# A change to a kernel

A Trainium2 kernel in raw Bass. Each change is traced through the code before it is run; then its result is given, and at the end why.

## The inputs

From the reference program:

~~~python
D_MODEL = 1024
BATCH = 1
SEQ = 256
DEPTH = 2
HEAD_DIM = 64
N_HEADS_A = 4
N_HEADS_B = 4
N_HEADS_C = 4
N_HEADS_D = 4
N_KV_D = 2
DIFF_DIM = HEAD_DIM // 2
IDX_HEADS = 8
IDX_DIM = 64
TOPK_MAX = 256
WINDOW = 128
BLOCK = 128
D_FF = 4 * D_MODEL
D_PLE = 256
ROPE_THETA = 10000.0
EPS = 1e-6
NEG_INF = -1e30
MIX_WIDTH = (N_HEADS_A + N_HEADS_B + N_HEADS_C + N_HEADS_D) * HEAD_DIM
SPLIT_WIDTHS = (
    N_HEADS_A * HEAD_DIM, N_HEADS_A * HEAD_DIM, N_HEADS_A * HEAD_DIM,
    IDX_HEADS * IDX_DIM, IDX_DIM, IDX_HEADS,
    N_HEADS_B * HEAD_DIM, N_HEADS_B * HEAD_DIM, N_HEADS_B * HEAD_DIM,
    N_HEADS_B,
    N_HEADS_C * HEAD_DIM, N_HEADS_C * HEAD_DIM, N_HEADS_C * HEAD_DIM,
    N_HEADS_D * HEAD_DIM, N_KV_D * HEAD_DIM, N_KV_D * HEAD_DIM,
)
D_IN = sum(SPLIT_WIDTHS)
D_MIX = D_MODEL
A_DIM = D_MIX // 4
A_GROUPS = 4
A_CHUNK = 128
B_HEAD_DIM = 128
B_DIM = D_MIX // 2
B_HEADS = B_DIM // B_HEAD_DIM
B_CONV = 4
B_CHUNK = 64
C_HEAD_DIM = 64
C_QBLOCK = 128
def setup_inputs(seed=0):
    out = dict(first_inputs(seed))
    for name, value in second_inputs(seed + 1).items():
        if name != "x":
            out[name + "_2"] = value
    return out
def setup_inputs(seed=0):
    import zlib
    import numpy as np
    out = dict(_drawn_inputs(seed))
    spreads = {}
    factors = {'lambda_q2': 3.304,
     'a_ln_g_2': 25.028,
     'a_ln_b_2': 28.665,
     'a_bs_2': 7.547,
     'b_norm_g_2': 14.982}
    for name, (base, spread) in spreads.items():
        noise = np.random.default_rng([zlib.crc32(name.encode()), seed]).standard_normal(out[name].shape)
        drawn = base * np.exp(spread * noise) if base else spread * noise
        out[name] = __import__('jax').numpy.asarray(drawn.astype(out[name].dtype))
    for name, factor in factors.items():
        out[name] = (out[name] * factor).astype(out[name].dtype)
    return out
~~~

## The kernel

This version passes the check below. Parts that the changes do not touch are left out, as marked.

~~~python
import math
from contextlib import ExitStack
import numpy as np
import concourse.bass as bass
from concourse import mybir
F32 = mybir.dt.float32
F32R = mybir.dt.float32r
I32 = mybir.dt.int32
U32 = mybir.dt.uint32
ALU = mybir.AluOpType
ACT = mybir.ActivationFunctionType
AX_X = mybir.AxisListType.X
P = 128
D = 1024
S = 256
# ... lines 16 to 28 left out
D_Q, D_K, D_V, D_IN = 2892, 3148, 3276, 3404
# ... lines 30 to 62 left out
    half = HD // 2
# ... lines 64 to 104 left out
        self.sem, self.made, self.seen = sem, 0, {}
# ... lines 106 to 108 left out
def build(nc, at, n_const, const_d, w, out_d):
# ... lines 110 to 150 left out
    G = ctx.enter_context(nc.psum_tensor("G", [P, 6, 512], F32))
    T = [G[:, 4 + i, :] for i in range(2)]
# ... lines 153 to 188 left out
    PROJ = ar(0, NTB * D_IN).rearrange("p (t n) -> p t n", t=NTB)
# ... lines 190 to 197 left out
    PT = ar(o, 1024).rearrange("p (k m t) -> p k m t", k=2, m=4)
# ... lines 199 to 333 left out
    pv_done, o_ready = sig("pv_ready"), sig("o_ready")
# ... lines 335 to 448 left out
        for n, use in enumerate(TILES):
# ... lines 450 to 501 left out
    UNITS = [(kind, j, tb) for tb in range(NTB) for kind, j in (("c", 0), ("c", 1), ("d", 0), ("b", 0), ("a", 0))]
    NU = len(UNITS)
# ... lines 504 to 506 left out
    DOT_R = PT.rearrange("p k m t -> p (k m t)")
# ... lines 508 to 522 left out
    def prob_bank(u, kb):
        return G[:, 0, :] if kb == 1 and u >= NU - 2 else T[0]
# ... lines 525 to 539 left out
    def _(pe):
# ... lines 541 to 601 left out
        def cols_tile(slots, j, tb, width, bank, groups=range(4), product=product, dst=G):
            bh, bl = slot_cols_of(ring_hi, slots[0], width), slot_cols_of(ring_lo, slots[1], width)
            toks = slice(tb * P, (tb + 1) * P)
            for k in groups:
                last = product(dst[:, bank, 0:width], xTh[:, 4 * j + k, toks], xTl[:, 4 * j + k, toks], bh[:, k, :], bl[:, k, :],
                               j == 0 and k == 0, j == 1 and k == 3)
            return last
        def rows_tile(slots, m, ah, al, k0, n, tb, out, groups=range(4), product=product):
            bh, bl = slot_rows_of(ring_hi, slots[0], m), slot_rows_of(ring_lo, slots[1], m)
            toks = slice(tb * P, (tb + 1) * P)
            for q in groups:
                k, h = q // 2, q % 2
                cs = slice(h * 512, (h + 1) * 512)
                last = product(out[:, h, :], ah[:, k0 + k, toks], al[:, k0 + k, toks], bh[:, k, cs], bl[:, k, cs],
# ... lines 616 to 619 left out
        def lead(src, ready, part, banks_of, slots_per_half, tail, after_first=None, ahead=1):
# ... lines 621 to 665 left out
        def first_cols(src, ready, widths, by, times=1, by2=None, ahead=1):
# ... lines 667 to 742 left out
        def product_tokens(src, ready, by, tail, after_first=None):
# ... lines 744 to 750 left out
        for l in range(DEPTH):
# ... lines 752 to 767 left out
            def head_source(q, tb):
# ... lines 769 to 771 left out
                return PROJ[:, tb, col:col + P]
# ... lines 773 to 793 left out
                    for tb in range(NTB):
                        last = cols_tile(slots, j, tb, 512, b + tb)
                    last.then_inc(w_used.sem, 1)
                    if (i, j) == (2, 1) and l == 0:
                        pe.wait_ge(rows_loaded.sem, N_ROWS)
                        transposes(0, [(T[0][:, 0:N_TAPS], TAPS), (T[0][:, N_TAPS:N_TAPS + 8], ABS)])
                    if (i, j) == (2, 1):
                        pe.wait_ge(d2pe.sem, d2pe.next("pe"))
                        head_transposes(0, *QK_I[0])
                        head_transposes(1, *QK_I[1])
                    if (i, j) == (3, 0):
                        pe.wait_ge(d2pe.sem, d2pe.next("pe"))
                        head_transposes(0, *QK_I[2])
                        head_transposes(1, *QK_B[0])
                    if (i, j) == (3, 1):
                        bank_free_t(0)
                        index_dots(0)
                    if (i, j) == (4, 0):
                        pe.wait_ge(d2pe.sem, d2pe.next("pe"))
                        head_transposes(0, *QK_A[0])
                        head_transposes(1, *QK_A[1])
                        index_dots(1)
                    if (i, j) == (4, 1):
                        head_transposes(0, *QK_B[1])
                        index_dots(2)
                for tb in range(NTB):
                    chunk_made([b + tb], ("act",))
            last_cols = []
            widths = [sum(n1 - n0 for n0, n1 in pieces) for pieces in IN_CHUNKS[5:]]
            def last_columns(j, tb):
                bank = Sp[:, j // 2, :] if tb else G[:, 2 - 2 * (j // 2), :]
                width = widths[j // 2]
                bh, bl = slot_cols_of(ring_hi, last_cols[j][0], width), slot_cols_of(ring_lo, last_cols[j][1], width)
                toks = slice(tb * P, (tb + 1) * P)
                for k in range(4):
                    kk = 4 * (j % 2) + k
                    last = product(bank[:, 0:width], xTh[:, kk, toks], xTl[:, kk, toks], bh[:, k, :], bl[:, k, :], kk == 0, kk == KT - 1)
                if tb:
                    last.then_inc(w_used.sem, 1)
                elif j % 2:
                    last.then_inc(in_half.sem, 1)
            for j in range(LEAD):
                last_cols.append(weights())
                if j % 2 == 0:
                    banks_free([2 - j])
                last_columns(j, 0)
                if j % 2:
                    chunk_made([3 - j], ("act",))
            def logits(u):
                kind, j, tb = UNITS[u]
                nk = P * (tb + 1)
                out = g_map(u, nk)
                if kind == "a":
                    pe.wait_ge(mask_made.sem, NTB * l + tb + 1)
                if kind == "b" and tb == 0:
                    pe.wait_ge(d2pe.sem, d2pe.next("pe"))
                mask = MKA[:, tb, 0:nk] if kind == "a" else (MKS if kind == "d" else MKC)[:, 2 * P - nk:2 * P]
                for h in range(2):
                    pe.matmul(out[:, 2 * h:2 * h + 2, :], IDR[:, :], mask.unsqueeze(1).to_broadcast([P, 2, nk]), start=True, stop=False, skip_group_check=True)
                mp = maps(kind, j)
                if kind == "b":
                    for n, m in enumerate(ORDER):
                        h = ORDER[m]
                        for kb in range(tb + 1):
                            sums = NUP[:, 0:P] if kb == tb else NUP[:, P:2 * P]
                            pe.matmul(out[:, m, kb * P:(kb + 1) * P], LF[:, kb, h:h + 1].to_broadcast([P, P]), sums, start=False, stop=False, skip_group_check=True)
                for n, m in enumerate(ORDER):
                    p0, qb, kb, kd = mp[m][:4]
                    last = pe.matmul(out[:, m, :], QKT[p0:p0 + kd, qb, tb * P:(tb + 1) * P], QKT[p0:p0 + kd, kb, 0:nk],
                                     start=False, stop=True, skip_group_check=True)
                last.then_inc(scores.sem, 1)
            def prob_transposes(u, kb):
                if kb == 0:
                    pe.wait_ge(probs.sem, probs.next("pe"))
                bank = prob_bank(u, kb)
                transposes(0, [(bank[:, m * P:(m + 1) * P], PROBS[:, u % 2, m, kb * P:(kb + 1) * P]) for m in range(4)], act_takes=True,
                           other=kb == 1 and u >= NU - 2)
            def values(u, taken=None):
                kind, j, tb = UNITS[u]
                if taken is None:
# ... lines 874 to 887 stand in the diff
                if half:
                    pe.wait_ge(cd_ready.sem, NTB * l + tb + 1)
                else:
                    pe.wait_ge(o_ready.sem, NU * l + NU // 2 * (tb + 1))
                bank = half_bank(tb, half)
                other = half == 1
                kept = t_free[0]
                transposes(0, [(bank[:, k * P:(k + 1) * P], XN[:, tb, (4 * half + k) * P:(4 * half + k + 1) * P]) for k in range(4)], parts=True,
                           other=other)
                if other:
                    half_taken.append(t_free[0])
                    t_free[0] = kept
            half_taken = []
            out_slots = []
            def out_rows(j, tb, groups=range(4)):
                if len(out_slots) == j:
                    out_slots.append(weights())
                bh, bl = slot_rows_of(ring_hi, out_slots[j][0], 2), slot_rows_of(ring_lo, out_slots[j][1], 2)
                toks = slice(tb * P, (tb + 1) * P)
                dst = G[:, 2:4, :] if tb else Sp
                for q in groups:
                    k, h = q // 2, q % 2
                    kk = (2 * j + k + 4) % KT
                    cs = slice(h * 512, (h + 1) * 512)
                    last = product(dst[:, h, :], xTh[:, kk, toks], xTl[:, kk, toks], bh[:, k, cs], bl[:, k, cs], j == 0 and k == 0, j == 3 and k == 1)
                return last
            rotated_transposes(QK_C, 0, c_rotated)
            pe.wait_ge(idx_taken.sem, len(DOTS) * (l + 1))
            last_columns(0, 1)
            banks_free(range(4))
            bank_free_t(0)
            logits(0)
            logits(1)
            rotated_transposes(QK_D, 0, d_rotated)
            last_columns(1, 1)
            bank_free_t(1)
            for u in range(NU):
                tb = UNITS[u][2]
                prob_transposes(u, 0)
                if u == 3:
                    pe.wait_ge(c_taken[0].sem, c_taken[1])
                if u + 2 < NU:
                    logits(u + 2)
                if tb:
                    prob_transposes(u, 1)
                probs_taken = t_free[0]
                if u == 5:
                    out_rows(1, 0, range(2))
                    output_transposes(0, 0)
                    out_rows(1, 0, range(2, 4))
                if u in (6, 7):
                    out_rows(2, 0, range(2 * (u - 6), 2 * (u - 5)))
                if u == 8:
                    out_rows(3, 0, range(2))
                    output_transposes(1, 1)
                if u == 9:
                    out_rows(3, 0, range(2, 4)).then_inc(g_half.sem, 1)
                    pe.wait_ge(half_taken[1][0].sem, half_taken[1][1])
                    out_rows(0, 1, range(2))
                values(u, probs_taken)
                if u == 2:
                    pe.wait_ge(g_act.sem, G_ACT * l + 2 * IN_N - 1)
                    kept = t_free[0]
                    rotated_transposes(QK_C, 1, c_rotated, Sp[:, 0, :])
                    c_taken, t_free[0] = t_free[0], kept
                    last_columns(2, 1)
                if u == 3:
                    rotated_transposes(QK_D, 1, d_rotated)
                    output_transposes(0, 1)
                    last_columns(3, 1)
                if u == 4:
                    pe.wait_ge(g_act.sem, G_ACT * l + 2 * IN_N)
                    pe.wait_ge(half_taken[0][0].sem, half_taken[0][1])
                    out_rows(0, 0)
            made["act"] += NTB
            out_rows(0, 1, range(2, 4)).then_inc(w_used.sem, 1)
            output_transposes(1, 0)
            out_rows(1, 1).then_inc(w_used.sem, 1)
            bank_free_t(0)
            out_rows(2, 1).then_inc(w_used.sem, 1)
# ... lines 968 to 1024 left out
        def dilated_logits(u):
# ... lines 1026 to 1029 left out
            for m in ORDER:
                p0, qb, kb, kd = mp[m][:4]
                out = (T[m // 2] if u == 0 else G[:, m // 2, :])[:, (m % 2) * nk:(m % 2 + 1) * nk]
                last = pe.matmul(out, QKT2[p0:p0 + kd, qb, u * P:(u + 1) * P], QKT2[p0:p0 + kd, kb, 0:nk], start=True, stop=True)
# ... lines 1034 to 1037 left out
        def dilated_transposes(u, kb):
            if kb == 0:
                pe.wait_ge(probs.sem, probs.next("pe"))
            transposes(1, [(T[1][:, m * P:(m + 1) * P], L2[:, u, m, kb * P:(kb + 1) * P]) for m in range(4)])
        def dilated_values(u):
            bank_free_t(1)
            for m in range(4):
                vcol, head = maps("e")[m][4:]
                for kb in range(u + 1):
                    for toks in HALVES:
                        last = pe.matmul(G[toks, 2 + u, head * 64:(head + 1) * 64], PT2[:, kb, m, toks], P2[:, kb, vcol:vcol + 64],
                                         start=(kb == 0), stop=(kb == u), skip_group_check=True)
            last.then_inc(pv_done.sem, 1)
        for l in range(DEPTH):
            def chunk_dots(bank, q0):
                for i in range(8):
                    tb, h = i // 4, i % 4
                    for rows in HALVES:
                        toks = slice(tb * P + rows.start, tb * P + rows.stop)
                        last = pe.matmul(bank[rows, i * CHUNK:(i + 1) * CHUNK], CV[:, 4 + h, toks], CV[:, q0 + h, toks], start=True, stop=True,
# ... lines 1058 to 1061 left out
            for q, i in enumerate(SEQ2):
# ... lines 1063 to 1112 left out
                if i in (3, 6):
# ... lines 1114 to 1116 left out
                    for b in range(2):
                        o_ = (b + (2 if i == 3 else 0)) * 512
                        last = pe.matmul(Sp[:, b, :], ones, SQ[:, o_:o_ + 512], start=True, stop=True)
# ... lines 1120 to 1247 left out
        def route(tb, ks, low):
            toks = slice(tb * P, (tb + 1) * P)
            for k in ks:
                if low:
                    last = pe.matmul(ROUTE[:, tb, 0, :], xTl[:, k, toks], RWh[:, k, :], start=False, stop=k == KT - 1, skip_group_check=True)
                else:
                    last = pe.matmul(ROUTE[:, tb, :, :], xTh[:, k, toks], RWS[:, k, :], start=k == 0, stop=False, skip_group_check=True)
# ... lines 1255 to 1314 left out
        def expert_pe(i, first=False):
# ... lines 1316 to 1328 left out
            def down_e(hf, c0, c1):
                hi8, lo8 = (a[:, :, :].rearrange("p u n -> p (u n)") for a in (e_hi, e_lo))
                for c_ in range(c0, c1):
                    k, h, o_ = c_ // 2, c_ % 2, 512 * c_
                    if c_ == 0 or (o_ + 511) // HALF > (o_ - 1) // HALF:
                        pe.wait_ge(w_lo.sem, i * UNITS_E + (U0 + (4 + hf) * KT + (o_ + 511) // HALF + 1))
                    kk = hf * JT + k
                    last = product(Sp[:, h, :], hEh[:, kk, :], hEl[:, kk, :], hi8[:, o_:o_ + 512], lo8[:, o_:o_ + 512],
                                   kk == 0, kk == FT2 - 1)
                    if (o_ + 512) // HALF > o_ // HALF:
# ... lines 1339 to 1391 left out
    def _(act):
# ... lines 1393 to 1418 left out
        def high_evac(i, dst, bank=None):
# ... lines 1420 to 1437 left out
        def mean_square_of_product(tb, src=G):
# ... lines 1439 to 1454 left out
        def heads_evac(dst, bank=T[0]):
# ... lines 1456 to 1458 left out
        def exps(u):
            kind, j, tb = UNITS[u]
            nk = P * (tb + 1)
            act.wait_ge(maxed.sem, maxed.next("act"))
            if kind == "d":
                nc.scalar.activation(esk[:, u % 2, :], esk[:, u % 2, :], ACT.Exp)
            for m in range(4):
                last = nc.scalar.activation(PROBS[:, u % 2, m, 0:nk], g_map(u, nk)[:, m, :], ACT.Exp, scale=SCALE[kind],
                                            bias=nmx[:, u % 2, m:m + 1], accum_out=rsum[:, u % 2, m:m + 1])
            last.then_inc(probs.sem, 1)
        def scaled_evac(tb, halves=range(2)):
            for i in halves:
                n_x[i] += 1
                act.wait_ge(x_scaled[i].sem, n_x[i])
                nc.scalar.activation(xTh[:, 4 * i:4 * i + 4, tb * P:(tb + 1) * P], scaled_of(tb, i), ACT.Copy).then_inc(x_hi[i].sem, 1)
        def first_square(tb):
            act.wait_ge(x_loaded[tb].sem, 16)
            nc.scalar.activation(JUNK[:, tb, :], X[:, tb, :], ACT.Square, scale=D ** -0.5, accum_out=ssq[:, tb:tb + 1]).then_inc(s_ssq.sem, 1)
        for l in range(DEPTH):
            if l == 0:
                scaled_evac(0, [0])
                high_parts(1)
                scaled_evac(0, [1])
                high_parts(LEAD)
                first_square(0)
                scaled_evac(1)
                first_square(1)
                act.wait_ge(d2a.sem, d2a.next("act"))
                nc.scalar.activation(SN[:, :, :], KK_[:, :, :], ACT.Sin)
                nc.scalar.activation(SH[:, :, :], KK_[:, :, :], ACT.Sin, scale=0.5).then_inc(a2d.sem, 1)
            def columns_taken(i, tb, src):
                c0 = 0
                for n0, n1 in IN_CHUNKS[i]:
                    last = nc.scalar.activation(PROJ[:, tb, n0:n1], src[:, c0:c0 + n1 - n0], ACT.Copy, scale=1.0 if l else rstd[:, tb:tb + 1])
                    c0 += n1 - n0
                last.then_inc(g_act.sem, 1)
            def dots_taken(r):
                act.wait_ge(idx_s.sem, idx_s.next("act"))
                if r:
                    act.wait_ge(d2a.sem, d2a.next("act"))
                if r < 2:
                    nc.scalar.activation(DOT_R, Sp[:, :, :].rearrange("p b n -> p (b n)"), ACT.Relu).then_inc(idx_taken.sem, 1)
                else:
                    nc.scalar.activation(DOT_LAST[0], Sp[:, 0, :], ACT.Relu)
                    nc.scalar.activation(DOT_LAST[1], Sp[:, 1, :], ACT.Relu).then_inc(idx_taken.sem, 1)
            def tables():
                if l == 0:
                    act.wait_ge(c_loaded[1].sem, 16)
                nc.scalar.activation(IDR[:, :], ident, ACT.Copy)
                nc.scalar.activation(MKC[:, :], c("nm"), ACT.Copy, scale=-1.0)
                nc.scalar.activation(MKS[:, :], c("nm_slide"), ACT.Copy, scale=-1.0)
                nc.scalar.activation(NUP[:, 0:P], c("upper1")[:, 0:P], ACT.Copy, scale=-1.0 / SCALE["b"])
            for i in range(5):
                full(1)
                if i == 3:
                    heads_evac(QKT[:, 8:9, :])
                    evac(QKT[:, 9:11, :])
                if i == 4:
                    heads_evac(QKT[:, 0:2, :])
                    evac(QKT[:, 2:4, :])
                    dots_taken(1)
                full(1)
                if i == 0 and l == 0:
                    act.wait_ge(s_rstd.sem, NTB)
                for tb in range(NTB):
                    columns_taken(i, tb, G[:, 2 * (i % 2) + tb, :])
                if i == 2 and l == 0:
                    act.wait_ge(d2a.sem, d2a.next("act"))
                    nc.scalar.activation(RWh, RW[:, :, :], ACT.Copy)
                    nc.scalar.activation(lamt, lamt, ACT.Exp).then_inc(a2d.sem, 1)
                if i == 2:
                    heads_evac(QKT[:, 4:6, :])
                    evac(QKT[:, 6:8, :])
                if i == 3:
                    dots_taken(0)
                    tables()
            heads_evac(QKT[:, 11:13, :])
            met(0, LEAD)
            dots_taken(2)
            act.wait_ge(d2a.sem, d2a.next("act"))
            step(act, nc.scalar.activation(GL[:, :, :], GL[:, :, :], ACT.Abs), astep)
            step(act, nc.scalar.activation(GL[:, :, :], GL[:, :, :], ACT.Exp, scale=-1.0), astep)
            nc.scalar.activation(GL[:, :, :], GL[:, :, :], ACT.Ln, bias=c("one")).then_inc(a2d.sem, 1)
            act.wait_ge(in_half.sem, 2 * l + 1)
            columns_taken(5, 0, G[:, 2, :])
            act.wait_ge(in_half.sem, 2 * l + 2)
            columns_taken(6, 0, G[:, 0, :])
            heads_evac(QKT[:, QK_C:QK_C + 4, 0:P])
            nc.scalar.activation(warm[:, l:l + 1], c("one"), ACT.Exp)
            heads_evac(QKT[:, QK_D:QK_D + 4, 0:P])
            exps(0)
            exps(1)
# ... lines 1551 to 1556 stand in the diff
                    columns_taken(5, 1, Sp[:, 0, :])
                if 1 <= u <= 4:
                    exps(u + 1)
                if u in HIGH_AT:
                    met(1, LEAD)
                if u == 5:
                    high_evac_half(xTh[:, 0:4, 0:P])
                if u == 8:
                    high_evac(0, xTh[:, 4:8, P:2 * P], half_bank(1, 1))
                if u == 2:
                    heads_evac(QKT[:, QK_C:QK_C + 4, P:2 * P], Sp[:, 0, :])
# ... lines 1568 to 1575 stand in the diff
            def mixed(tb):
                mean_square_of_product(tb, G if tb else Sp)
                if tb == 0:
                    high_evac_half(xTh[:, 0:4, P:2 * P])
                    met(0, 1)
            normed_in(4, mixed)
            n_up = n_use["act"]
            def hidden_side(ch):
                for m in range(2):
                    if m == 0:
                        act.wait_ge(h_full.sem, N_HT * l + ch - 1)
                    else:
                        act.wait_ge(w_used.sem, n_up + 2 * (ch + 1))
                    src = (G[:, 2 * m:2 * m + 2, :] if ch % 2 == 0 else Sp[:, :, :] if m else G[:, 4:6, :])[:, :, S:2 * S]
                    nc.scalar.activation(HBT[:, ch % 2, 2 * m:2 * m + 2, :], src, ACT.Copy).then_inc(h_side.sem, 1)
            def hidden_high(ch):
                for m in range(2):
                    act.wait_ge(h_made.sem, 2 * (N_HT * l + ch - 2) + m + 1)
                    nc.scalar.activation(hTh[:, 4 * ch + 2 * m:4 * ch + 2 * m + 2, :], HBT[:, ch % 2, 2 * m:2 * m + 2, :], ACT.Copy).then_inc(h_hi.sem, 1)
            for ch in range(9):
                if ch < 2:
                    full(2)
                    b = 2 * (ch % 2)
                    nc.scalar.activation(HB[:, ch % 2, :, :], G[:, b:b + 2, :], ACT.Relu).then_inc(g_act.sem, 1)
                if ch > 2:
                    hidden_side(ch - 1)
                if 2 <= ch < 8:
                    met(1)
                if ch in (1, 2):
                    for j in range(2):
                        high_evac(j, hTh[:, 4 * ch - 4 + 2 * j:4 * ch - 2 + 2 * j, :])
                if ch > 2:
                    hidden_high(ch - 1)
                if 2 <= ch < 8:
                    met(1)
            met(1)
            high_evac(0, PLETh[:, :, :])
            met(15, 0)
            mean_square_of_product(0)
            met(0, 1)
            block_evac(0)
            met(0, 2)
            mean_square_of_product(1)
            act.wait_ge(pe2a.sem, pe2a.next("act"))
            nc.scalar.activation(PLR[:, 0, :], Sp[:, :, :].rearrange("p b n -> p (b n)"), ACT.Copy).then_inc(a2pe.sem, 1)
            met(1, 3)
            act.wait_ge(w_used.sem, n_use["act"])
            nc.scalar.activation(PLR[:, 1, :], Sp[:, :, :].rearrange("p b n -> p (b n)"), ACT.Copy).then_inc(a2d.sem, 1)
            met(0, 4)
            block_evac(1)
            def gate(tb):
                block_sum(tb)
                nc.scalar.activation(XN[:, tb, :], G[:, 2 * tb:2 * tb + 2, :].rearrange("p b n -> p (b n)"), ACT.Sigmoid).then_inc(g_act.sem, 1)
                if tb == 0 and l + 1 < DEPTH:
                    met(0, 1)
            if l + 1 < DEPTH:
                normed_in(4, gate)
            else:
                met(4, 0)
                gate(0)
                met(0, 2)
                block_evac(0)
                gate(1)
                met(0)
        for l in range(DEPTH):
            met(0, LEAD)
            block_evac(1)
            def norms(o_):
                act.wait_ge(pe2a.sem, pe2a.next("act"))
                sq = SQ[:, o_:o_ + 1024]
                step(act, nc.scalar.activation(sq, Sp[:, :, :].rearrange("p b n -> p (b n)"), ACT.Ln, bias=c("eps")), astep)
                nc.scalar.activation(sq, sq, ACT.Exp, scale=-0.5).then_inc(a2d.sem, 1)
            def conv_silu(g):
                act.wait_ge(d2a.sem, d2a.next("act"))
                cv = CV[:, 4 * g:4 * g + 4, :]
                step(act, nc.scalar.activation(cv, cv, ACT.Silu), astep)
                if g < 2:
                    nc.scalar.activation(SQ[:, 1024 * g:1024 * (g + 1)], cv.rearrange("p b s -> p (b s)"), ACT.Square).then_inc(a2pe.sem, 1)
            def dilated_exps(u):
                act.wait_ge(maxed.sem, maxed.next("act"))
# ... lines 1656 to 1668 left out
            for q, i in enumerate(SEQ2):
# ... lines 1670 to 1679 left out
                if i in (0, 4):
                    for tb in range(NTB):
                        o_ = A2 if i == 0 else Z2
                        last = nc.scalar.activation(P2[:, tb, o_:o_ + 512], G[:, b + tb, :], ACT.Gelu_apprx_tanh if i == 0 else ACT.Silu)
# ... lines 1684 to 1686 left out
                else:
                    o_ = BA2 + (n0 - 2560)
                    nc.scalar.activation(P2[:, 1, o_:o_ + n1 - n0], G[:, b + 1, 0:n1 - n0], ACT.Copy).then_inc(g_act.sem, 1)
# ... lines 1690 to 1828 left out
    def _(dve):
# ... lines 1830 to 1856 left out
        def low_evac(i, dst, high, bank=None):
# ... lines 1858 to 1872 left out
        def block_evac(tb):
            for i in range(2):
                ks, toks = slice(4 * i, 4 * i + 4), slice(tb * P, (tb + 1) * P)
                low_evac(i, xTl[:, ks, toks], xTh[:, ks, toks])
# ... lines 1877 to 1891 left out
        def g_tokens(tb, src=G):
            return src[:, 2 * tb:2 * tb + 2, :].rearrange("p b n -> p (b n)")
        def normed_product(tb, gain, src=G):
# ... lines 1895 to 1924 left out
        def gained(tb):
# ... lines 1926 to 1929 left out
            for i in range(2):
                ks, toks = slice(4 * i, 4 * i + 4), slice(tb * P, (tb + 1) * P)
                n_x[i] += 1
                dve.wait_ge(x_hi[i].sem, n_x[i])
                v.tensor_tensor(xTl[:, ks, toks], scaled_of(tb, i), xTh[:, ks, toks].bitcast(F32), ALU.subtract).then_inc(x_taken[i].sem, 1)
# ... lines 1935 to 1969 left out
        for l in range(DEPTH):
# ... lines 1971 to 1981 left out
            def rotate(col, heads, s=None):
                for tb in range(NTB):
                    do(rope(PROJ[:, tb, col:col + heads * 64], RCOS[:, tb, :], RSIN[:, tb, :], heads, 64, ROPE_A, ROPE_B), s if tb else None)
            def add_dots(r, s=None):
                tb, h0, n = DOTS[r]
                sc = NMA[:, tb, 0:P * (tb + 1)]
                dve.wait_ge(idx_taken.sem, len(DOTS) * l + r + 1)
                for h in range(h0, h0 + n):
                    d = dot_map(DOT_R, tb, h) if r < 2 else DOT_LAST[h % 2][:, h // 2 % 2 * 256:][:, 0:256]
                    if h == 0:
                        do(v.tensor_scalar(sc, d, iws[:, tb, 0:1], None, ALU.mult))
                    else:
                        do(v.scalar_tensor_tensor(sc, d, iws[:, tb, h:h + 1], sc, ALU.mult, ALU.add), s if h == h0 + n - 1 else None)
            def choose(tb, first, last):
                nk = P * (tb + 1)
                sc = NMA[:, tb, 0:nk]
                nm = c("nm")[:, 2 * P - nk:2 * P]
                if first == 0:
                    do(v.tensor_tensor(sc, sc, nm, ALU.subtract))
                for _ in range(first, last):
                    do(v.max(top8, sc))
                    do(v.match_replace(sc, top8, sc, TAKEN))
                if last == N_CHOOSE:
                    do(v.tensor_scalar(sc, sc, TAKEN, -BIG, ALU.not_equal, ALU.mult))
                    do(v.tensor_tensor(MKA[:, tb, 0:nk], sc, nm, ALU.subtract), mask_made)
            for i in range(5):
                met(1)
                if i == 1 and l == 0:
                    lambda_sums()
                if i == 2 and l == 0:
                    t0()
                    do(v.tensor_copy(COLS[:, :], T[0][:, 0:N_TAPS + 8]), t_taken[0])
                if i == 4:
                    add_dots(0, d2a)
                met(1)
                dve.wait_ge(g_act.sem, l * G_ACT + 2 * (i + 1))
                if i == 0:
                    rotate(A_IQ, 8, d2pe)
                if i == 1:
                    rotate(A_IK, 1)
                    do(v.tensor_scalar(iws, PROJ[:, :, A_IW:A_IW + 8], IDX_HEADS ** -0.5 * HD ** -0.5, None, ALU.mult))
                    for tb in range(NTB):
                        do(v.tensor_copy(IKD[:, 0, tb, :].rearrange("p (r d) -> p r d", r=2),
                                         PROJ[:, tb, A_IK:A_IK + 64].unsqueeze(1).to_broadcast([P, 2, 64])), d2pe if tb else None)
                if i == 2:
                    rotate(A_Q, 8, d2pe)
                if i == 3 and l == 0:
                    parameters()
                    dve.wait_ge(c_loaded[1].sem, 16)
            add_dots(1, d2a)
            met(0, LEAD)
            do(v.tensor_tensor(LF[:, :, :], PROJ[:, :, B_F:B_F + 4], p_bf[:, lsl].unsqueeze(1).to_broadcast([P, NTB, 4]), ALU.add))
            do(v.tensor_copy(GL[:, :, :], LF[:, :, :]), d2a)
            do(v.tensor_copy(nsink.rearrange("p (i j) -> p i j", i=2), p_sink[:, lsl].rearrange("p (j i) -> p i j", i=2)))
            choose(0, 0, N_CHOOSE)
            do(v.tensor_scalar(NUP[:, P:2 * P], c("upper1")[:, 0:P], -1.0 / SCALE["b"], 1.0 / SCALE["b"], ALU.mult, ALU.add))
            dve.wait_ge(a2d.sem, a2d.next("dve"))
            do(v.scalar_tensor_tensor(LF[:, :, :], LF[:, :, :], 0.0, GL[:, :, :], ALU.min, ALU.subtract), d2pe)
            def maxima(u):
                kind, j, tb = UNITS[u]
                li = u % 2
                dve.wait_ge(scores.sem, scores.next("dve"))
                do(v.tensor_reduce(nmx[:, li, :], g_map(u, P * (tb + 1)), AX_X, ALU.max, negate=True))
                if kind == "d":
                    do(v.scalar_tensor_tensor(nmx[:, li, :], nmx[:, li, :], SCALE[kind], nsink, ALU.mult, ALU.min))
                    do(v.tensor_tensor(esk[:, li, :], nmx[:, li, :], nsink, ALU.subtract), maxed)
                else:
                    do(v.tensor_scalar(nmx[:, li, :], nmx[:, li, :], SCALE[kind], None, ALU.mult), maxed)
            def weigh(u):
                kind, j, tb = UNITS[u]
                li = u % 2
                dve.wait_ge(probs.sem, probs.next("dve"))
                if kind == "d":
                    do(v.tensor_tensor(rsum[:, li, :], rsum[:, li, :], esk[:, li, :], ALU.add))
                do(v.reciprocal(rinv[:, li, :] if kind == "c" else rinv[:, li, :].rearrange("p (j i) -> p i j", i=2),
                                rsum[:, li, :] if kind == "c" else rsum[:, li, :].rearrange("p (i j) -> p i j", i=2)))
                if kind == "c":
                    do(v.tensor_scalar(rinv[:, li, 2:4], rinv[:, li, 2:4], lamt[:, l:l + 1], None, ALU.mult))
            def out(u):
                kind, j, tb = UNITS[u]
                li = u % 2
                n = 2 if kind == "c" else 4
                dve.wait_ge(pv_done.sem, pv_done.next("dve"))
                o0 = O_COL[kind] + 128 * j
# ... lines 2066 to 2072 stand in the diff
                    do(v.tensor_tensor(both, src, weights_, ALU.mult))
                    do(v.tensor_tensor(dst, both[:, 0:2, :], both[:, 2:4, :], ALU.add), o_ready)
                else:
                    do(v.tensor_tensor(dst, src, weights_, ALU.mult), o_ready)
            def sublayer_squares(tb):
                oc = XN[:, tb, 512:768]
                cs = slice(4 * tb, 4 * tb + 4)
                do(v.tensor_tensor(SQC, oc, oc, ALU.mult))
                do(v.tensor_reduce(ms8[:, cs], SQC.rearrange("p (h n) -> p h n", h=4), AX_X, ALU.add))
                do(v.tensor_scalar(ms8[:, cs], ms8[:, cs], 1.0 / HD, EPS, ALU.mult, ALU.add), d2p)
            def sublayer_norm(tb):
                dve.wait_ge(p2d.sem, p2d.next("dve"))
                oh = XN[:, tb, 512:768].rearrange("p (h d) -> p h d", h=4)
                do(v.tensor_tensor(oh, oh, r8[:, 4 * tb:4 * tb + 4].unsqueeze(2).to_broadcast([P, 4, 64]), ALU.mult))
                do(v.tensor_tensor(oh, oh, p_sub[:, l, :].unsqueeze(1).to_broadcast([P, 4, 64]), ALU.mult), cd_ready)
            def low_evac_half(half, tb):
                ks, toks = slice(4 * half, 4 * half + 4), slice(tb * P, (tb + 1) * P)
                low_evac(0, xTl[:, ks, toks], xTh[:, ks, toks], half_bank(tb, half))
            def between(u):
                if u in (1, 6):
                    sublayer_squares(u // 5)
                if u in (2, 7):
                    sublayer_norm(u // 5)
                if u == 3:
                    low_evac_half(1, 0)
                if u in LOW_AT:
                    met(1, LEAD)
                if u < len(CHOOSE_AT) and CHOOSE_AT[u]:
                    choose(1, sum(CHOOSE_AT[:u]), sum(CHOOSE_AT[:u + 1]))
            maxima(0)
            maxima(1)
            add_dots(2)
            weigh(0)
            for u in range(NU):
                if u + 2 < NU:
                    maxima(u + 2)
                if u < 5:
                    out(u)
                if u + 1 < NU:
                    weigh(u + 1)
                if u == 5:
                    low_evac_half(0, 0)
                if u == 8:
                    low_evac_half(1, 1)
                if u in LOW_MID:
                    met(1, LEAD)
                if u in LOW_HALVES:
                    low_half(LOW_HALVES.index(u))
                    n_use["dve"] += LOW_HALVES.index(u)
                if u >= 5:
                    out(u)
                between(u)
            normed_in(4, lambda tb: normed_product(tb, VEC[:, 0, :], G if tb else Sp), VEC[:, 1, :], lambda: low_evac_half(0, 1))
            def hidden_sums(ch):
                for m in range(2):
                    dve.wait_ge(h_side.sem, 2 * (N_HT * l + ch - 2) + m + 1)
                    src = (G[:, 2 * m:2 * m + 2, :] if ch % 2 == 0 else Sp[:, :, :] if m else G[:, 4:6, :])[:, :, 0:S]
                    hb = HBT[:, ch % 2, 2 * m:2 * m + 2, :]
                    do(v.tensor_tensor(hb, src, hb, ALU.add), h_added)
                    do(v.scalar_tensor_tensor(hb, hb, 0.0, hb, ALU.max, ALU.mult), h_made)
            def hidden_low(ch):
                for m in range(2):
                    dve.wait_ge(h_hi.sem, 2 * (N_HT * l + ch - 2) + m + 1)
                    ks = slice(4 * ch + 2 * m, 4 * ch + 2 * m + 2)
                    v.tensor_tensor(hTl[:, ks, :], HBT[:, ch % 2, 2 * m:2 * m + 2, :], hTh[:, ks, :].bitcast(F32), ALU.subtract).then_inc(h_lo.sem, 1)
            for ch in range(9):
                if ch < 2:
                    met(2)
                    dve.wait_ge(g_act.sem, l * G_ACT + 2 * IN_N + ch + 1)
                    do(v.tensor_tensor(HB[:, ch % 2, :, :], HB[:, ch % 2, :, :], HB[:, ch % 2, :, :], ALU.mult), hb_ready)
                if ch > 2:
                    hidden_sums(ch - 1)
                if 2 <= ch < 8:
                    met(1)
                if ch in (1, 2):
                    for j in range(2):
                        ks = slice(4 * ch - 4 + 2 * j, 4 * ch - 2 + 2 * j)
                        low_evac(j, hTl[:, ks, :], hTh[:, ks, :])
                if ch > 2:
                    hidden_low(ch - 1)
# ... lines 2153 to 2227 left out
        for l in range(DEPTH):
# ... lines 2229 to 2282 left out
            for q, i in enumerate(SEQ2):
# ... lines 2284 to 2307 left out
                elif i >= 5:
                    o_ = BA2 + (n0 - 2560)
                    do(v.tensor_copy(P2[:, 0, o_:o_ + n1 - n0], G[:, b, 0:n1 - n0]), g_dve)
# ... lines 2311 to 2597 left out
    def _(pool):
        g = nc.gpsimd
        def load(dst, src, s=loaded):
# ... lines 2601 to 2621 left out
        def asked(dst, src, n, s_in=d2p, s_out=p2d):
# ... lines 2623 to 2641 left out
        for l in range(DEPTH):
# ... lines 2643 to 2646 left out
            def rotated(col, heads, width, tb, s=None):
                cos, sin = (RCOS32, RSIN32) if width == 32 else (RCOS, RSIN)
                n = heads * width
                rope(PROJ[:, tb, col:col + n], cos[:, tb, :], sin[:, tb, :], heads, width, XN[:, 1, 0:n], XN[:, 1, 256:256 + n], s)
            def sliding(tb):
                rotated(D_Q, 4, 64, tb)
                rotated(D_K, 2, 64, tb)
                for q, col in enumerate((D_K, D_K + 64)):
                    last = g.tensor_copy(IKD[:, 1 + q, tb, :].rearrange("p (r d) -> p r d", r=2),
                                         PROJ[:, tb, col:col + 64].unsqueeze(1).to_broadcast([P, 2, 64]))
# ... lines 2657 to 2749 left out
~~~

## The check

Each version is built for the chip and then run in the instruction-level simulator with its race detector on. The run must end, and the outputs must be finite and agree with the reference within bounds. A version can fail by a data race, a semaphore race, a deadlock, NaN or inf, wrong values, a read of memory that it has not written, or a refusal by the build. The simulator fills memory that was never written with NaN and refuses most reads of bytes that still belong to an earlier tile. The race detector takes semaphore waits and drains, with what follows from them, as order. Queue order serves between TensorE's matmuls and transposes, except in the row-tile case below; on another engine it does not order a compute instruction's write after an earlier compute instruction's read, whatever the distance. It also counts as data races, when nothing orders them, two engines on one PSUM bank and 32-partition quadrant, reads included; two matmuls from different row tiles of one tiling mode into one bank and quadrant; and two Pool instructions in which different Q7 cores both read or both write the same 16 partitions, the cores being counted from each operand's start partition. A wait on an engine's compute instruction covers its earlier compute instructions. Most reads of SBUF or PSUM bytes last written under another tensor's name are refused, padding included.

## Change 1, to the kernel above

~~~diff
--- before.py
+++ after.py
@@ -874,14 +874,15 @@
                     bank_free_t(0)
                 else:
                     pe.wait_ge(taken[0].sem, taken[1])
-                if u:
-                    pe.wait_ge(o_ready.sem, NU * l + u)
+                if u > 1:
+                    pe.wait_ge(o_ready.sem, NU * l + u - 1)
                 mp = maps(kind, j)
+                half = T[1][:, u % 2 * 256:u % 2 * 256 + 256]
                 for m in range(4):
                     vcol, o_ = mp[m][4:]
                     for kb in range(tb + 1):
                         for toks in HALVES:
-                            last = pe.matmul(T[1][toks, o_ * 64:(o_ + 1) * 64], PT[:, kb, m, toks], PROJ[:, kb, vcol:vcol + 64],
+                            last = pe.matmul(half[toks, o_ * 64:(o_ + 1) * 64], PT[:, kb, m, toks], PROJ[:, kb, vcol:vcol + 64],
                                              start=(kb == 0), stop=(kb == tb), skip_group_check=True)
                 last.then_inc(pv_done.sem, 1)
             def output_transposes(tb, half):
@@ -1551,6 +1552,8 @@
             n_used = n_use["act"]
             for u in range(NU):
                 for kb in range(UNITS[u][2] + 1):
+                    if kb and u + 1 < NU:
+                        exps(u + 1)
                     heads_evac(PT[:, kb, :, :], prob_bank(u, kb))
                 if u == 0:
                     act.wait_ge(w_used.sem, n_used + 2)
@@ -1568,8 +1571,6 @@
                 if u == 3:
                     heads_evac(QKT[:, QK_D:QK_D + 4, P:2 * P])
                     high_evac(0, xTh[:, 4:8, 0:P], half_bank(0, 1))
-                if u >= 4 and u + 2 < NU:
-                    exps(u + 2)
                 if u == 3:
                     act.wait_ge(w_used.sem, n_used + 4)
                     columns_taken(6, 1, Sp[:, 1, :])
@@ -2066,7 +2067,7 @@
                 dst = XN[:, tb, o0:o0 + 64 * n].rearrange("p (m d) -> p m d", m=n)
                 if kind == "c":
                     dst = XN[:, tb, O_COL[kind]:O_COL[kind] + 256].rearrange("p (b q d) -> p q b d", b=2, q=2)[:, j]
-                src = T[1][:, 0:256].rearrange("p (m d) -> p m d", m=4)
+                src = T[1][:, u % 2 * 256:u % 2 * 256 + 256].rearrange("p (m d) -> p m d", m=4)
                 weights_ = rinv[:, li, :].unsqueeze(2).to_broadcast([P, 4, 64])
                 if kind == "c":
                     both = AT_[:, 6:8, :].rearrange("p b (m d) -> p (b m) d", m=2)
~~~

### Trace

1. The diff, hunk by hunk.
- Hunk 1, PE `values(u)`: the wait on `o_ready` goes from `NU * l + u` (for u ≥ 1) to `NU * l + u - 1` (for u ≥ 2). The output matmuls now write `half = T[1][:, u % 2 * 256 : u % 2 * 256 + 256]`, which is PSUM `G[:, 5, :]`.
- Hunk 2, ACT unit loop: `exps(u + 1)` is added before `heads_evac(PT[:, kb, :, :], prob_bank(u, kb))` when `kb` is 1 and `u + 1 < NU`. It touches `maxed`, `probs`, `PROBS`, `rsum`, `g_map`.
- Hunk 3, ACT: `exps(u + 2)` for `u >= 4` is removed, and with it its `maxed` wait and `probs` increment at that place.
- Hunk 4, DVE `out(u)`: `src` reads the same half of `T[1]` by `u % 2`.

2. Geometry. `G` is `[P, 6, 512]` fp32, so each `G[:, i, :]` is 512 × 4 = 2048 bytes, and `T[1] = G[:, 5, :]`. The Trainium skill, "PSUM — Partial Sum Buffer", gives a bank as 2 KiB per partition. Even units use columns 0 to 255 (bytes 0 to 1023 of the bank), odd units columns 256 to 511 (bytes 1024 to 2047). With `o_` at most 3, `o_ * 64 + 64 = 256` stays inside `half`. The slices are in bounds and legal for PE and DVE, and both halves lie in one bank.

3. Partitions. `values` loops `for toks in HALVES` and writes `half[toks, ...]`. `out(u)` reads `T[1][:, ...]` over all 128 partitions, that is all four quadrants. Any matmul of `values` therefore shares a bank and a quadrant with any `out` read.

4. Counts on `o_ready`. `UNITS` has 5 `(kind, j)` pairs × `NTB` = 2 blocks, so `NU` = 10. `out(u)` increments `o_ready` once, on its last instruction, so after `out(u)` of layer `l` the value is `10 l + u + 1`. The old wait `NU * l + u` in `values(u)` meant that `out(u - 1)` had finished. The new one, `NU * l + u - 1`, is reached by `out(u - 2)`. For l = 0:
- u = 0: no wait, writes columns 0 to 255.
- u = 1: no wait, writes columns 256 to 511; `out(0)` is not waited for.
- u = 2: waits for 1, which is `out(0)`; `out(1)` is not waited for.
- u = 5: waits for 4, which is `out(3)`.
- u = 9: waits for 8, which is `out(7)`.
The same bytes were last read by `out(u - 2)`, so byte reuse is closed by the new wait. The bank is a separate question.

5. Does another wait order `values(1)` after `out(0)`? DVE runs `maxima(0)`, `maxima(1)`, `add_dots(2)`, `weigh(0)`, then for u = 0 `maxima(2)`, `out(0)`, `weigh(1)`. `out(0)` starts after `dve.wait_ge(pv_done.sem, ...)`, met by the last matmul of `values(0)`. PE between `values(0)` and `values(1)` runs:
- `prob_transposes(1, 0)`, waiting on `probs` from `exps(1)`. That waits on `maxed` from `maxima(1)`, which stands before `out(0)` on DVE.
- `logits(3)`; unit 3 is `("b", 0, 0)`, so `pe.wait_ge(d2pe.sem, d2pe.next("pe"))` runs. Its increment is the `LF` instruction ahead of `maxima(0)`, again before `out(0)`.
- `values(1, probs_taken)`, waiting on ACT's `heads_evac(PT[:, 0], T[0])` of trip u = 1.
ACT before that evacuation has run `exps(0)`, `exps(1)`, the u = 0 evacuation, `act.wait_ge(w_used.sem, n_used + 2)` and `columns_taken(5, 1, ...)`. `w_used` comes from PE. `exps(2)` comes only after the evacuation, under `1 <= u <= 4`, and it rests on `maxima(2)`, still ahead of `out(0)`. `HIGH_AT`, `met`, `transposes` and `heads_evac` are left out; none of the printed lines makes PE or ACT wait on `out(0)` or a later DVE instruction here. So the matmuls of `values(1)` into bank 5 and the DVE read `tensor_tensor(both, src, weights_, ALU.mult)` of bank 5 are unordered.

6. Is that a fault at disjoint columns? The Trainium skill, "PSUM — Partial Sum Buffer", states that two engines on one bank and quadrant collide whether they touch the same bytes or disjoint columns, and that PSUM is to be guarded by bank and quadrant, not by address. The check counts that pair as a data race. The pair is `values(1)` and `out(0)` in layer 0.

7. The same pair at later trips. For u = 2, `values(2)` follows the evacuation of trip 2, which follows `exps(2)` and `maxima(2)`, well before `out(1)`: unordered too. For u = 5, the evacuation with kb = 1 now follows `exps(6)`, which waits on `maxima(6)`. DVE runs that in its trip u = 4 before `out(4)`, so `values(5)` is unordered with `out(4)`. The pattern repeats through the loop.

8. Written bits. `start=(kb == 0)` clears the bits of the whole bank on the quadrants written, and leaves data alone. Each `m` finishes its kb = 0 and kb = 1 matmuls before the next `start` on those quadrants, and the other half holds finished sums. Values in the other half survive.

9. The `exps` sequence. Before: 0, 1, then `exps(u + 1)` for u = 1 to 4 (2 to 5), then `exps(u + 2)` for u = 4 to 7 (6 to 9). After: kb = 1 exists for u = 5 to 9, and `u + 1 < 10` gives u = 5 to 8, so 6 to 9. Ten calls in order, so `maxed` and `probs` counts match.

10. Can the new position block? On ACT trip 5 the order is evacuation kb = 0, `exps(6)`, evacuation kb = 1. `exps(6)` needs `maxima(6)`, which needs `logits(6)`, issued on PE trip 4 before `values(4)`. DVE reaches `maxima(6)` after `out(3)` and `weigh(4)`, which need only `values(3)` and `exps(4)`. On trip 8, `exps(9)` needs `maxima(9)` of DVE trip 7, after `weigh(7)` and `out(6)`; those need `exps(7)` and `values(6)`, both earlier. No cycle appears among the printed waits. `exps(6)` writes `PROBS[:, 0]`, last read by the transposes of unit 4, whose evacuation ACT already waited for. `rsum[:, 0]` was read by `weigh(4)`, which precedes `maxima(6)` on DVE, so the `maxed` wait covers it.

11. Logits banks. `logits(u + 2)` is issued after `prob_transposes(u, 0)` has waited on `probs` from `exps(u)`; that line is unchanged and the move does not bypass it. `g_map` is left out.

12. Weighing. Hunks 2 and 3 keep counts and show no cycle. Hunks 1 and 4 keep bytes apart but leave PE writes and DVE reads of bank `G[:, 5, :]` without order, from u = 1 of layer 0 onwards, on every schedule as far as the semaphore graph goes. The build should accept the kernel, and the race detector should stop first at `values(1)` against `out(0)`, a PSUM bank conflict.

Verdict before the run: it fails with a data race (chance of passing: 4 in 100).

### Result

The version failed with a data race.

~~~text
PsumBankConflict: PSUM bank conflict (core 0): PE WRITE(G) and the earlier DVE READ(G) both use PSUM bank 5, partitions 0-31, and nothing orders them: the earlier instruction is DVE instruction #131 and engine PE is only synchronized with DVE instructions through #121.
Prior Instruction I-13210 : DVE TensorTensor wait:S[pv_ready]>=1 out=[dt.float32@AT__set+768:[[1024, 128], [1, 256]]] in=[dt.float32@G_set+2560:[[3072, 128], [1, 256]], dt.float32@SM_set+704:[[900, 128], [1, 4], [0, 64]]] op=AluOpType.mult  update:S[dve_step]++1
Current Instruction I-1640 :  PE Matmult wait:S[probs_taken]>=8 out=[dt.float32@G_set+2816:[[3072, 64], [1, 64]]] in=[dt.float32@ARENA_set+2700:[[17472, 128], [1, 64]], dt.float32@ARENA_set+14232:[[17472, 128], [1, 64]]] start_tensor_calc=True stop_tensor_calc=True tile_size=(128, 64) tile_position=(0, 0) 
~~~

## Why change 1 failed

Another version passed the same check. Against the failing version:

~~~diff
--- before.py
+++ after.py
@@ -874,15 +874,14 @@
                     bank_free_t(0)
                 else:
                     pe.wait_ge(taken[0].sem, taken[1])
-                if u > 1:
-                    pe.wait_ge(o_ready.sem, NU * l + u - 1)
+                if u:
+                    pe.wait_ge(o_ready.sem, NU * l + u)
                 mp = maps(kind, j)
-                half = T[1][:, u % 2 * 256:u % 2 * 256 + 256]
                 for m in range(4):
                     vcol, o_ = mp[m][4:]
                     for kb in range(tb + 1):
                         for toks in HALVES:
-                            last = pe.matmul(half[toks, o_ * 64:(o_ + 1) * 64], PT[:, kb, m, toks], PROJ[:, kb, vcol:vcol + 64],
+                            last = pe.matmul(T[1][toks, o_ * 64:(o_ + 1) * 64], PT[:, kb, m, toks], PROJ[:, kb, vcol:vcol + 64],
                                              start=(kb == 0), stop=(kb == tb), skip_group_check=True)
                 last.then_inc(pv_done.sem, 1)
             def output_transposes(tb, half):
@@ -2067,7 +2066,7 @@
                 dst = XN[:, tb, o0:o0 + 64 * n].rearrange("p (m d) -> p m d", m=n)
                 if kind == "c":
                     dst = XN[:, tb, O_COL[kind]:O_COL[kind] + 256].rearrange("p (b q d) -> p q b d", b=2, q=2)[:, j]
-                src = T[1][:, u % 2 * 256:u % 2 * 256 + 256].rearrange("p (m d) -> p m d", m=4)
+                src = T[1][:, 0:256].rearrange("p (m d) -> p m d", m=4)
                 weights_ = rinv[:, li, :].unsqueeze(2).to_broadcast([P, 4, 64])
                 if kind == "c":
                     both = AT_[:, 6:8, :].rearrange("p b (m d) -> p (b m) d", m=2)
~~~

`G` is `[P, 6, 512]` fp32, so `T[1] = G[:, 5, :]` is one 2 KiB bank, and the two halves chosen by `u % 2` both lie in it. The message's offsets name the pair: the DVE read at `G_set+2560` = 5 × 512 with `pv_ready>=1` is `out(0)`, and the matmul at `G_set+2816` = 2560 + 256 is the first one of `values(1)`. With `if u > 1`, `values(1)` has no `o_ready` wait. Its other waits reach only DVE instruction #121, while the read is #131.

The deciding rule comes from the check's message and from the Trainium skill, "PSUM — Partial Sum Buffer": two engines may not use one bank and quadrant at once, even at disjoint columns. In the passing kernel the same matmuls and read were protected by `pe.wait_ge(o_ready.sem, NU * l + u)`, which `out(u - 1)` meets.

The repair restores `if u:` with that wait, so `values(1)` waits for 1, the increment at the end of `out(0)`. This is a cure, since it orders the accesses. The return of `src` and the matmul output to columns 0 to 255 keeps writer and reader matched; restoring the wait alone was not run. A chip would be harmed on any run where the two accesses overlap in time: the skill reports a collision error and mostly wrong data for the colliding reader.

The trace in hindsight. Steps 5 and 6 decided it, naming the reported pair. Step 7 is false in "`values(5)` is unordered with `out(4)`": `output_transposes(0, 0)` runs first on that trip and waits for `o_ready` ≥ `NU // 2 * 1` = 5, which `out(4)` gives. "The pattern repeats through the loop" also fails at u = 8: `output_transposes(1, 1)` waits on `cd_ready` from `sublayer_norm(1)`, which follows `out(7)`. Step 12's "from u = 1 of layer 0 onwards" carries the same overreach. Step 5 rested on left-out `met`, `transposes` and `heads_evac`; the message's #121 against #131 settles that they gave no order. Steps 10 and 11 rested on left-out helpers and `g_map`; the passing version keeps the moved `exps`, which clears them in the simulator.

To carry over. When a change double-buffers a PSUM output by columns and relaxes the wait on the reader, check whether both buffers lie in one 2 KiB bank and share quadrants. If they do, the matmuls must still wait for the previous trip's read, so trace the first trip that lost its wait.
